# A change to a kernel

A Trainium2 kernel in raw Bass. Each change is traced through the code before it is run; then its result is given, and at the end why.

## The inputs

From the reference program:

~~~python
D_MODEL = 1024
BATCH = 1
SEQ = 1024
DEPTH = 2
GRID_W = 64
CTX_LEN = 256
EPS = 1e-6
F_GROUPS = 4
F_GDIM = 64
F_WIDTH = F_GROUPS * F_GDIM
NA_HEADS = 8
HEAD_DIM = 64
NA_WIDTH = NA_HEADS * HEAD_DIM
NA_WIN_R = 8
NA_WIN_C = 16
ATTN_SCALE = HEAD_DIM ** -0.5
ROPE_BASE = 10000.0
ROPE_HALF = HEAD_DIM // 2
ROPE_PER_AXIS = HEAD_DIM // 4
CONV_WIDTH = 256
CONV_K = 3
N_BRANCH = 3
COL_F = 0
COL_Q = COL_F + F_WIDTH
COL_K = COL_Q + NA_WIDTH
COL_V = COL_K + NA_WIDTH
COL_CX = COL_V + NA_WIDTH
COL_CB = COL_CX + CONV_WIDTH
COL_CC = COL_CB + CONV_WIDTH
COL_G = COL_CC + CONV_WIDTH
IN_WIDTH = COL_G + N_BRANCH * D_MODEL
N_EXPERTS = 16
N_GROUPS = 4
EXPERTS_PER_GROUP = N_EXPERTS // N_GROUPS
TOPK_GROUPS = 1
TOP_K = 2
D_EXPERT = 512
MOE_BLOCK = 128
kernel_name = 'hybrid_fourier_na_conv_grouped_moe_dit'
_drawn_inputs = setup_inputs
def setup_inputs(seed: int = 0) -> dict:
    key = jax.random.key(seed)
    ks = jax.random.split(key, 24)
    D = D_MODEL
    def nrm(k, shape, scale):
        return jax.random.normal(k, shape, jnp.float32) * scale
    return {
        'x': nrm(ks[0], (BATCH, SEQ, D), 1.0),
        'c': nrm(ks[1], (BATCH, D), 1.0),
        'ctx': nrm(ks[2], (BATCH, CTX_LEN, D), 1.0),
        'c_ctx': nrm(ks[3], (D,), 1.0),
        'ada_w': nrm(ks[4], (DEPTH, D, 6 * D), 0.5 * D ** -0.5),
        'ada_b': nrm(ks[5], (DEPTH, 6 * D), 0.02),
        'norm1_g': 1.0 + nrm(ks[6], (DEPTH, D), 0.05),
        'w_in': nrm(ks[7], (DEPTH, D, IN_WIDTH), D ** -0.5),
        'qn_g': 1.0 + nrm(ks[8], (DEPTH, HEAD_DIM), 0.05),
        'kn_g': 1.0 + nrm(ks[9], (DEPTH, HEAD_DIM), 0.05),
        'rpb': nrm(ks[10], (DEPTH, NA_HEADS, 2 * NA_WIN_R - 1, 2 * NA_WIN_C - 1), 0.2),
        'conv_w': nrm(ks[11], (DEPTH, CONV_K, CONV_WIDTH), CONV_K ** -0.5),
        'w_f': nrm(ks[12], (DEPTH, F_WIDTH, D), F_WIDTH ** -0.5),
        'w_na': nrm(ks[13], (DEPTH, NA_WIDTH, D), NA_WIDTH ** -0.5),
        'w_cv': nrm(ks[14], (DEPTH, CONV_WIDTH, D), CONV_WIDTH ** -0.5),
        'w_o': nrm(ks[15], (DEPTH, D, D), D ** -0.5),
        'norm2_g': 1.0 + nrm(ks[16], (DEPTH, D), 0.05),
        'router_w': nrm(ks[17], (D, N_EXPERTS), D ** -0.5),
        'router_b': nrm(ks[18], (N_EXPERTS,), 0.01),
        'w1': nrm(ks[19], (DEPTH, N_EXPERTS, D, D_EXPERT), D ** -0.5),
        'w3': nrm(ks[20], (DEPTH, N_EXPERTS, D, D_EXPERT), D ** -0.5),
        'w2': nrm(ks[21], (DEPTH, N_EXPERTS, D_EXPERT, D), D_EXPERT ** -0.5),
    }
def setup_inputs(seed=0):
    import zlib
    import numpy as np
    out = dict(_drawn_inputs(seed))
    spreads = {}
    factors = {'qn_g': 5.909, 'kn_g': 5.512, 'rpb': 6.499}
    for name, (base, spread) in spreads.items():
        noise = np.random.default_rng([zlib.crc32(name.encode()), seed]).standard_normal(out[name].shape)
        drawn = base * np.exp(spread * noise) if base else spread * noise
        out[name] = __import__('jax').numpy.asarray(drawn.astype(out[name].dtype))
    for name, factor in factors.items():
        out[name] = (out[name] * factor).astype(out[name].dtype)
    return out
~~~

## The kernel

This version passes the check below. Parts that the changes do not touch are left out, as marked.

~~~python
import concourse.bass as bass
from concourse import mybir
from contextlib import ExitStack
import numpy as np
F32 = mybir.dt.float32
F32R = mybir.dt.float32r
I32 = mybir.dt.int32
ALU = mybir.AluOpType
ACT = mybir.ActivationFunctionType
AX = mybir.AxisListType
P = 128
D = 1024
DEPTH = 2
SEQ = 1024
CTX = 256
GRID_W = 64
# ... lines 17 to 31 left out
BLOCK_R, BLOCK_C = 8, 16
# ... lines 33 to 38 left out
EXP = 16
GROUPS = 4
DE = 512
# ... lines 42 to 59 left out
A_H = A_X + NT * D
# ... lines 61 to 65 left out
A_W13 = A_H
# ... lines 67 to 69 left out
    def __init__(self, sem, base=0):
        self.sem, self.base, self.n = sem, base, 0
# ... lines 72 to 77 left out
def hybrid_backbone(nc, a, out):
    with ExitStack() as es:
# ... lines 80 to 82 left out
        banks = [w[:, 512 * i:512 * i + 512] for w in wide for i in range(2)]
# ... lines 84 to 94 left out
        state = dict(
# ... lines 96 to 99 left out
            acc=nc.dram_tensor("acc", [TOK + P, D], F32).ap(),
            q_rows=nc.dram_tensor("q_rows", [TOK, NAW], F32).ap(),
            k_rows=nc.dram_tensor("k_rows", [TOK, NAW], F32).ap(),
            x_rows=nc.dram_tensor("x_rows", [TOK, D], F32).ap(),
# ... lines 104 to 114 left out
        def sem(name):
            n = names["used"]
            names["used"] += 1
            assert n < STAGE_SEMS
            return stage_semaphores.enter_context(
                nc.semaphore(f"{name}_{names['stage']}", num=sets[names["stage"] % 2][n]))
# ... lines 121 to 133 left out
        def place(at, *dims, dtype=F32):
            skip = at % 8
            start, n = at - skip, int(np.prod(dims)) + skip
            assert start + n <= ARENA
            if (start, n, dtype) not in placed:
                kind = "part" if dtype == F32R else "place"
                placed[start, n, dtype] = nc.alloc_sbuf_tensor_at(f"{kind}_{start}_{n}", [P, n], dtype,
                                                                  offset=arena_base + 4 * start)
            return shaped(placed[start, n, dtype][:, skip:n], dims)
        def part(at, *dims):
            return place(at, *dims, dtype=F32R)
        state["part"] = part
        state["sem"], state["place"], state["clear_last"] = sem, place, clear_last
# ... lines 147 to 162 left out
PLAN_BEFORE = 97
# ... lines 164 to 176 left out
def split_product(pe, out, left, right, first, last):
    pe.matmul(out, left[0], right[0], start=first, stop=False)
    pe.matmul(out, left[0], right[1], start=False, stop=False)
    return pe.matmul(out, left[1], right[0], start=False, stop=last)
# ... lines 181 to 187 left out
def apart(eng, passed):
    eng.sem_inc(passed, 1)
# ... lines 190 to 194 left out
        sem = s["sem"]
# ... lines 196 to 199 left out
        layer, chunk = divmod(self.chunks[i], self.CH)
# ... lines 201 to 222 left out
            dve.tensor_copy(self.rows[32 * j:32 * j + 2], self.s["banks"][6][32 * j:32 * j + 2, :])\
# ... lines 224 to 233 left out
        layer, chunk = divmod(self.chunks[i], self.CH)
        dve.wait_ge(self.turned, i + 1)
        at = V_ADAB + layer * 48 + 4 * chunk
# ... lines 237 to 251 left out
def arrive_and_project(s, layer, last):
    nc, sem, place, part, vec, mod, banks = (s[k] for k in ("nc", "sem", "place", "part", "vec", "mod", "banks"))
    HI, LO, U = part(A_H, NT, KD, P), part(A_X, NT, KD, P), place(A_U, NT, F_WIDTH)
    X, XN = place(A_H, NT, D), place(A_X, NT, D)
# ... lines 256 to 258 left out
    at = A_ATT
# ... lines 260 to 272 left out
    at = A_ATT + 26624
# ... lines 274 to 295 left out
    def wait_rows(eng, v, w, halves=2):
# ... lines 297 to 320 left out
    else:
        s_y, s_go = [sem(f"y_loaded_{t}") for t in range(5)], sem("adds_passed")
# ... lines 323 to 327 left out
    with nc.Block() as block:
        @block.sync
        def _(sp):
# ... lines 331 to 353 left out
            else:
# ... lines 355 to 357 left out
                for t in range(NT):
                    if t >= 5:
                        sp.wait_ge(s_y[t % 5], 16)
                    sp.dma_start(XN[:, t], s["acc"][t * P:(t + 1) * P]).then_inc(s_y[t % 5], 16)
# ... lines 362 to 486 left out
        def _(act):
            def round_weights(c, k):
                if k == 0:
                    act.wait_ge(s_w[c], 16)
                act.activation(whi[c][:, k], raw[c][:, k], ACT.Copy).then_inc(s_whi, 1)
# ... lines 492 to 496 left out
            def measure(t):
                if layer:
                    act.wait_ge(s_up, t + 1)
                    act.dma_start(s["x_rows"][t * P:(t + 1) * P], X[:, t]).then_inc(s_xst[t % 4], 16)
                    to = XN[:, t]
                else:
# ... lines 503 to 505 left out
                    to = junk
                act.activation(to, X[:, t], ACT.Square, accum_out=sq[:, t:t + 1]).then_inc(s_x2, 1)
# ... lines 508 to 510 left out
            def copy_turned(t):
                if layer:
                    act.wait_ge(s_xst[t % 4], 16 * (t // 4 + 1))
                for h in range(2):
                    act.wait_ge(s_turn, 2 * t + h + 1)
                    act.activation(HI[:, t, 4 * h:4 * h + 4].rearrange("p a b -> p (a b)"),
                                   banks[4 + 2 * (t % 2) + h][:], ACT.Copy).then_inc(s_hi, 1)
            def copy_f(t):
                n = place_of[F, t]
                act.wait_ge(s_mm, n + 1)
                act.activation(U[:, t], banks[n % 4][:, 0:256], ACT.Copy).then_inc(s_free, 1)
            def copy_v(t):
# ... lines 523 to 526 left out
                act.activation(res[t % 4], banks[n % 4][:], ACT.Copy).then_inc(s_vc, 1)
# ... lines 528 to 582 left out
            for m, (c, t) in enumerate(second):
                if c == Q and t < KD:
                    round_weights(K, t)
                if c == K and 4 <= t < 8:
                    if t == 4:
                        act.wait_ge(s_ahead[0], 16)
                    for k in (2 * t - 8, 2 * t - 7):
                        act.activation(chi[0][:, k], craw[:, 0, k], ACT.Copy).then_inc(s_chi, 1)
# ... lines 591 to 598 left out
        def _(dve):
# ... lines 600 to 603 left out
            def update(t):
                dve.wait_ge(s_y[t % 5], 16 * (t // 5 + 1))
# ... lines 606 to 767 left out
    for (at, tiles, n), rows, c0 in zip(SERIES, (twice, sums[:, FOLD2:FOLD], odd), (0, SEQ // 8, SEQ // 4)):
# ... lines 769 to 772 left out
def conv_branch(s, layer, last):
    nc, sem, place, vec, banks = s["nc"], s["sem"], s["place"], s["vec"], s["banks"]
    part = s["part"]
# ... lines 776 to 782 left out
    at = A_ATT + 4096 + 512
# ... lines 784 to 797 left out
    s_x, s_g, s_u, s_y = sem("conv_x"), sem("conv_gate"), sem("conv_u"), sem("conv_y")
# ... lines 799 to 806 left out
    with nc.Block() as block:
# ... lines 808 to 853 left out
        def _(act):
            for k in range(KD):
                act.activation(whi[1][:, k], wb[:, 1, k], ACT.Copy).then_inc(s_whi, 1)
            for n, (j, (t0, tn, _)) in enumerate(work):
# ... lines 858 to 860 left out
                act.activation(xc[n % 2][:, 0:tn], banks[3 * (n % 2)][:, 0:tn], ACT.Copy).then_inc(s_x, 1)
                multiplied(act, n, 1)
                act.activation(YC[:, j, t0:t0 + tn], banks[3 * (n % 2) + 1][:, 0:tn], ACT.Copy).then_inc(s_g, 1)
            act.wait_ge(s_g, len(work))
        @block.vector
        def _(dve):
            for k in range(KD):
                dve.wait_ge(s_whi, k + 1)
                dve.tensor_tensor(wlo[1][:, k], wb[:, 1, k], whi[1][:, k].bitcast(F32), ALU.subtract).then_inc(s_wlo, 1)
# ... lines 870 to 873 left out
            dve.tensor_tensor(odd, U[:, 0:FOLD], U[:, FOLD:NTX], ALU.subtract).then_inc(s_fold, 1)
# ... lines 875 to 882 left out
            done = Count(s_y)
            for n, (j, (t0, tn, off)) in enumerate(work):
                for q in range(3):
                    if q == 2:
                        dve.wait_ge(s_x, n + 1)
                        multiplied(dve, n, 2)
                        if n == NW:
                            dve.wait_ge(s_y, done.now())
# ... lines 891 to 901 left out
                for t0, tn, off in segs:
                    w = [vec[:, V_CONV + layer * 6 + j * 3 + i:V_CONV + layer * 6 + j * 3 + i + 1] for i in range(3)]
                    yy = y[:, t0:t0 + tn]
                    if done.n:
                        dve.wait_ge(s_y, done.now())
                    done.up(dve.tensor_scalar(yy, u[:, off:off + tn], w[0], None, ALU.mult))
                    for i in (1, 2):
                        dve.wait_ge(s_y, done.now())
                        done.up(dve.scalar_tensor_tensor(yy, u[:, off + i:off + i + tn], w[i], yy,
                                                         ALU.mult, ALU.add))
                    dve.wait_ge(s_y, done.now())
# ... lines 913 to 916 left out
            dve.wait_ge(s_y, done.now())
def fourier_branch(s, layer, last):
    nc, sem, place, banks = s["nc"], s["sem"], s["place"], s["banks"]
    U, FT = place(A_U, NT, F_WIDTH), place(A_FT, 2, TOK)
    H = SEQ // 2
    at = A_R
# ... lines 923 to 928 left out
    at = A_R + 16384
# ... lines 930 to 935 left out
    with nc.Block() as block:
# ... lines 937 to 983 left out
        def _(act):
# ... lines 985 to 995 left out
            for ct in range(2):
                act.wait_ge(s_mm, 3 + ct)
                act.activation(mid[:, ct:ct + 1], banks[ct][:, 0:1], ACT.Copy).then_inc(s_mid, 1)
                act.wait_ge(s_fm, ct + 1)
                act.activation(odd[ct], banks[5 + 2 * ct][:, 0:H], ACT.Copy).then_inc(s_odd, 1)
            if not last:
                for i in range(4):
                    act.wait_ge(s_mm, 5 + i)
                    act.activation(ab[:, i, 0:CTX], banks[i][:, 0:CTX], ACT.Copy).then_inc(s_ab, 1)
                act.wait_ge(s_ab, 12)
        @block.vector
        def _(dve):
            for ct in range(2):
# ... lines 1009 to 1011 left out
                dve.tensor_tensor(FT[:, ct, H + 1:SEQ], banks[4 + 2 * ct][:, H - 1:0:-1], odd[ct][:, H - 1:0:-1],
                                  ALU.subtract).then_inc(s_f, 1)
# ... lines 1014 to 1021 left out
    place = s["place"]
# ... lines 1023 to 1034 left out
def load_bias_rows(s, sp, layer, pair, k, loaded):
    to = attention_inputs(s)[2][(pair * 6 + k) % 3]
    for h in range(2):
        c0 = h * (LOCAL + CTX)
        sp.dma_start(to[:, c0:c0 + LOCAL], s["a"]["bias"][layer, pair, k, :, h]).then_inc(loaded, 16)
def attention(s, layer, last):
    nc, sem, place, banks, wide, ident = s["nc"], s["sem"], s["place"], s["banks"], s["wide"], s["ident"]
    ATT = place(A_ATT, PAIRS, TOK)
    at = A_R
# ... lines 1044 to 1053 left out
    at = A_QK + 2 * TOK + 3 * BIAS_SLOT
# ... lines 1055 to 1097 left out
    with nc.Block() as block:
# ... lines 1099 to 1147 left out
        def _(pe):
# ... lines 1149 to 1220 left out
            done, turns = 0, 0
            for step, (what, i, half) in enumerate(steps):
# ... lines 1223 to 1225 left out
                if done:
                    pe.wait_ge(s_bi, 2 * done)
# ... lines 1228 to 1249 left out
        def _(dve):
# ... lines 1251 to 1280 left out
            def copy_turned(n):
                w = 512 if local(n) else CTX
                dve.wait_ge(s_t[1], n + 1)
                if n >= 2:
                    dve.wait_ge(s_pv, n - 1)
                dve.tensor_copy(pt[n % 2][:, 512:512 + w], banks[5][:, 0:w]).then_inc(s_c[1], 1)
            def normalise(n):
# ... lines 1288 to 1291 left out
                if local(n):
                    rb, cb = divmod(j, 4)
                    to = ATT[:, pair, 0:SEQ].rearrange("p (r c) -> p r c", c=GRID_W)
                    to = to[:, BLOCK_R * rb:BLOCK_R * (rb + 1), BLOCK_C * cb:BLOCK_C * (cb + 1)]
# ... lines 1296 to 1320 left out
        def _(act):
            def copy_queries(pair, half, turns):
                act.wait_ge(s_kt, 2 * turns + 1)
                if not half:
                    act.activation(QT[pair % 2][:, 0:SEQ], wide[0][:], ACT.Copy).then_inc(s_qc, 1)
                elif last:
                    act.sem_inc(s_qc, 1)
                else:
                    act.activation(QT[pair % 2][:, SEQ:TOK], banks[0][:, 0:CTX], ACT.Copy).then_inc(s_qc, 1)
# ... lines 1330 to 1335 left out
            def copy_first(n):
# ... lines 1337 to 1340 left out
                act.activation(pt[n % 2][:, 0:w], banks[4][:, 0:w], ACT.Copy).then_inc(s_c[0], 1)
            def copy_rest(n):
                c = slice(0, 3 * P) if local(n) else slice(2 * P, 3 * P)
                act.wait_ge(s_t[2], n + 1)
                act.activation(pt[n % 2][:, 8 * P + c.start:8 * P + c.stop], banks[6][:, c], ACT.Copy).then_inc(s_c[2], 1)
# ... lines 1346 to 1364 left out
    at, n = q * KD + sum(BRANCH_KS[:q]), KD + BRANCH_KS[q]
# ... lines 1366 to 1369 left out
def gates_and_merge(s, layer, last):
    nc, sem, place, banks, part = s["nc"], s["sem"], s["place"], s["banks"], s["part"]
    ATT, FT, YC = place(A_ATT, PAIRS, TOK), place(A_FT, 2, TOK), place(A_YC, 2, TOK)
    HI, LO = part(A_H, NT, KD, P), part(A_X, NT, KD, P)
    MERGED = merged_rows(s, last)
    branches = [(FT, 2), (ATT, 4), (YC, 2)]
    at = A_R + KD * TOK
# ... lines 1377 to 1436 left out
    with nc.Block() as block:
# ... lines 1438 to 1515 left out
        def _(act):
            def round_weights(i, q):
                act.wait_ge(s_w[q], i * 16 + 16)
                act.activation(whi[q], wb[q][:, 0:KD], ACT.Copy).then_inc(s_whi, 1)
                if q < whole:
                    act.activation(bhi[q], pairs_of(wb[q][:, KD:]), ACT.Copy).then_inc(s_bhi, 1)
# ... lines 1522 to 1525 left out
            def body(i, b, final, modulate):
                for n, (q, span) in enumerate(work):
# ... lines 1528 to 1536 left out
                    if final and (q, span) == (2, 0):
                        act.wait_ge(s_wo, 16)
                        for k in range(WO_AHEAD):
                            act.activation(ohi[:, k], wo[:, k], ACT.Copy).then_inc(s_ohi, 1)
                    if final and (q, span) == (2, 1):
                        act.wait_ge(s_mg, 2 + (KD - 1) * 2 * NS + NS + 1)
                        act.activation(m0hi, MERGED[:, :, 0:P], ACT.Copy).then_inc(s_m0hi, 1)
# ... lines 1544 to 1551 left out
            for q in range(whole):
                for k in range(branches[q][1]):
                    act.activation(high(q, k), branches[q][0][:, k, 0:SEQ], ACT.Copy).then_inc(s_shi, 1)
            chunks(act, body)
        @block.vector
        def _(dve):
            def leave_weights(i, q):
                dve.wait_ge(s_whi, i * 3 + (q + 1))
                dve.tensor_tensor(wlo[q], wb[q][:, 0:KD], whi[q].bitcast(F32), ALU.subtract).then_inc(s_wlo, 1)
# ... lines 1561 to 1576 left out
            def keep_mods(i, b, q):
                done = i * 3 + (3 * b + q + 1)
                dve.wait_ge(s_sum, done)
# ... lines 1580 to 1586 left out
            def body(i, b, final, modulate):
                for n, (q, span) in enumerate(work):
# ... lines 1589 to 1596 left out
                    if q == 0:
                        to = MERGED[:, bass.ds(i + b, 1), t0:t0 + tn].rearrange("p o n -> p (o n)")
                    else:
                        c = b * 2 * NS + n - NS
                        to = prod[c % 2][:, 0:tn]
# ... lines 1602 to 1606 left out
                    if final and (q, span) == (2, 0):
                        for k in range(WO_AHEAD):
                            dve.wait_ge(s_ohi, k + 1)
                            dve.tensor_tensor(olo[:, k], wo[:, k], ohi[:, k].bitcast(F32), ALU.subtract).then_inc(s_olo, 1)
                    if final and (q, span) == (2, 1):
                        dve.wait_ge(s_m0hi, 1)
                        dve.tensor_tensor(m0lo, MERGED[:, :, 0:P], m0hi.bitcast(F32), ALU.subtract).then_inc(s_m0lo, 1)
# ... lines 1614 to 1618 left out
            for q in range(whole):
                for k in range(branches[q][1]):
                    dve.wait_ge(s_shi, 2 * q + k + 1)
                    dve.tensor_tensor(src_lo[q][:, k, 0:SEQ], branches[q][0][:, k, 0:SEQ], high(q, k).bitcast(F32),
                                      ALU.subtract).then_inc(s_slo, 1)
# ... lines 1624 to 1640 left out
        def _(pool):
# ... lines 1642 to 1645 left out
            def body(i, b, final, modulate):
                for n, (q, span) in enumerate(work):
# ... lines 1648 to 1653 left out
                    to = MERGED[:, bass.ds(i + b, 1), t0:t0 + tn].rearrange("p o n -> p (o n)")
                    apart(pool, s_pool)
                    pool.tensor_tensor(to, to, prod[c % 2][:, 0:tn], ALU.add).then_inc(s_mg, 1)
# ... lines 1657 to 1661 left out
        mm = pe.matmul(bank[:, j * P:(j + 1) * P], col.broadcast_to([P, P]), s["ident"][:], start=True, stop=True)
    return mm
def mix_and_route(s, layer, last):
    nc, sem, place, vec, mod, banks, part = (s[k] for k in ("nc", "sem", "place", "vec", "mod", "banks", "part"))
    NQ = NTX if last else NT
    NW = 1 if last else 2
    MERGED, MLO, MHI = merged_rows(s, last), part(A_R, KD, SEQ if last else TOK), part(A_H, NT, KD, P)
    at = A_R + KD * TOK
# ... lines 1670 to 1677 left out
    at = A_R + KD * TOK + 8192
# ... lines 1679 to 1691 left out
        at, size = free[0], int(np.prod(dims))
        free[0] += (size + 7) // 8 * 8
        return place(at, *dims)
    S, M, OH = ([cell(*dims) for _ in range(2)] for dims in ((2, EXP), (2, EXP), (2, 2 * EXP)))
# ... lines 1696 to 1700 left out
    nb, acc, nbr, cmp, cols, before = cell(8), cell(EXP), cell(EXP), cell(EXP), cell(8), cell(EXP)
# ... lines 1702 to 1722 left out
    w2 = place(A_W13 + 32768, 2, DE // P, D)[:, 0]
    s_w0 = sem("w13_loaded")
    s["first_w2"] = s["lasting_sem"]("first_w2_loaded")
# ... lines 1726 to 1746 left out
    with nc.Block(no_gpsimd_drain=True) as block:
        @block.sync
        def _(sp):
# ... lines 1750 to 1773 left out
            for t in range(NQ):
# ... lines 1775 to 1782 left out
                to = s["out"][0] if last else s["x_rows"]
                sp.dma_start(to[t * P:(t + 1) * P], X[t % 3]).then_inc(s_xst[t % 3], 16)
# ... lines 1785 to 1803 left out
            sp.dma_start(w2, s["a"]["w2"][layer, 0]).then_inc(s["first_w2"], 16)
# ... lines 1805 to 1920 left out
        def _(act):
            def round_weights(h, k):
                if h and k % 4 == 0:
                    act.wait_ge(s_w[k // 4], 16)
                act.activation(whi[h][:, k], wo[h][:, k], ACT.Copy).then_inc(s_whi, 1)
            def round_merged(t):
                act.activation(MHI[:, t], MERGED[:, :, t * P:(t + 1) * P], ACT.Copy).then_inc(s_mhi, 1)
            def copy_turned(t):
                for h in range(2):
                    act.wait_ge(s_tn, 2 * t + h + 1)
                    act.activation(HT2[t][:, 4 * h:4 * h + 4].rearrange("p a b -> p (a b)"), banks[4 + h][:], ACT.Copy)\
                        .then_inc(s_tc, 1)
            def copy_parts(t):
# ... lines 1934 to 1936 left out
                act.activation(parts[t % 2], banks[6][:, P + t % 2 * P:P + t % 2 * P + P], ACT.Copy).then_inc(s_ptc, 1)
# ... lines 1938 to 1967 left out
            def round_first(i):
# ... lines 1969 to 1972 left out
                act.activation(fhi[:, at], fraw[:, at], ACT.Copy).then_inc(s_fhi, 1)
# ... lines 1974 to 2015 left out
        def _(dve):
# ... lines 2017 to 2070 left out
            def choose(p):
                to = OH[p % 2]
# ... lines 2073 to 2083 left out
                dve.tensor_tensor(M[p % 2].rearrange("p t e -> p (t e)"), to[:, 0], to[:, 1], ALU.add).then_inc(s_m, 1)
            def weigh(p):
                Sc, to = S[p % 2], OH[p % 2]
# ... lines 2087 to 2119 left out
            def leave_first(i):
                dve.wait_ge(s_fhi, i + 1)
                at = slice(i * QK, (i + 1) * QK)
                dve.tensor_tensor(flo[:, at], fraw[:, at], fhi[:, at].bitcast(F32), ALU.subtract).then_inc(s_flo, 1)
# ... lines 2124 to 2181 left out
            do(dve.tensor_copy(plan[:, PLAN_BEFORE + 2:PLAN_BEFORE + EXP + 1], before[0:1, 0:EXP - 1]))
# ... lines 2183 to 2189 left out
            for h in range(2):
                dve.wait_ge(s_fx, 2 * h + 2)
                at = slice(4 * h, 4 * h + 4)
                dve.tensor_tensor(xlo[:, at], xraw[:, at], xhi[:, at].bitcast(F32), ALU.subtract).then_inc(s_fxlo, 1)
# ... lines 2194 to 2196 left out
        def _(pool):
            def leave_merged(t):
                pool.wait_ge(s_mhi, t + 1)
                at = slice(t * P, (t + 1) * P)
                pool.tensor_tensor(MLO[:, :, at], MERGED[:, :, at], MHI[:, t].bitcast(F32), ALU.subtract)\
# ... lines 2202 to 2229 left out
def experts(s, layer, last):
    nc, sem, place, banks, part, vec = (s[k] for k in ("nc", "sem", "place", "banks", "part", "vec"))
    MAXB = ((SEQ if last else TOK) * 2 + EXP * (P - 1)) // P
    ROUNDS = MAXB // 2
    w13 = place(A_W13, 2, 2 * KD, DE)
    wlo, whi = part(A_W13, 2, 2 * KD, DE), part(A_W13 + 16384, 2, 2 * KD, DE)
    w2 = place(A_W13 + 32768, 2, DE // P, D)
    at = 0
    xb = [place(at + i * D, D) for i in range(2)]
    at += 2 * D
    xhi, xlo = [part(at + i * D, KD, P) for i in range(2)], [part(at + (2 + i) * D, KD, P) for i in range(2)]
    xraw = [place(at + (2 + i) * D, KD, P) for i in range(2)]
    at += 4 * D
    yb = [place(at + i * D, D) for i in range(2)]
    at += 2 * D
# ... lines 2245 to 2263 stand in the diff
    s_tx, s_xh, s_xl, s_h1, s_h3, s_sl, s_g = sem("slots_turned"), sem("slots_hi"), sem("slots_lo"), \
        sem("w1_product"), sem("w3_product"), sem("silu"), sem("gated")
    s_tg, s_gc, s_3c, s_done = sem("gated_turned"), sem("gated_copied"), sem("w3_product_copied"), sem("stores_done")
    s_y, s_yc, s_sp = sem("w2_product"), sem("y_copied"), sem("loads_passed")
# ... lines 2268 to 2279 left out
        return used
    def block_start(eng, n):
        return eng.value_load(plan[0:1, bass.ds(n + PLAN_START, 1)], min_val=0, max_val=EXP * CAP // P) * P
    with nc.Block(no_gpsimd_drain=True) as block:
# ... lines 2284 to 2291 stand in the diff
            if last:
                for h in range(2):
# ... lines 2294 to 2299 stand in the diff
                apart(sp, s_sp)
                load_w2(e)
            older = None
            for e in range(EXP):
                b = slot_of(e)
                if e >= 2:
                    before = sp.value_load(plan[0:1, PLAN_BEFORE + e:PLAN_BEFORE + e + 1], min_val=0, max_val=MAXB + 2)
# ... lines 2307 to 2309 left out
                for i in range(PIECES):
# ... lines 2311 to 2315 left out
                    if e >= 2:
                        sp.wait_ge(s_split, e * PIECES + i + 1)
                        if i % (PIECES // 2) == 0:
                            sp.wait_ge((s_h1, s_h3)[2 * i // PIECES], before + 1)
# ... lines 2320 to 2338 stand in the diff
                sp.dma_start(place(A_H, NT, D)[:, 0:NTX], s["x_rows"][0:SEQ].rearrange("(t p) d -> p t d", p=P))\
                    .then_inc(s_ahead[0], 16)
                for i, (c, n) in enumerate(((0, F_WIDTH), (3, NAW))):
# ... lines 2342 to 2354 stand in the diff
            pe.sem_inc(s_h3, 1)
            pe.sem_inc(s_y, 2)
            def turn_slots(half, b, n):
                if half == 0:
                    pe.wait_ge(s_xb[b], n // 2 * 16 + 16)
                pe.wait_ge(s_xh, n * 4 + (2 * half + 2))
                for j in range(4):
                    mm = pe.transpose(banks[half][:, j * P:(j + 1) * P],
                                      xb[b][:, (4 * half + j) * P:(4 * half + j + 1) * P], ident[:])
                mm.then_inc(s_tx, 1)
            def up(a, b, e, slot, between=None):
                for k in range(KD):
# ... lines 2367 to 2370 left out
                    mm = split_product(pe, banks[2 + a][:], (xhi[b][:, k, :], xlo[b][:, k, :]),
# ... lines 2372 to 2374 left out
            def turn_second():
                turn_slots(0, 1, 1)
                turn_slots(1, 1, 1)
            pe.sem_inc(s_tx, 2)
            up(0, 0, 0, slot_of(0))
# ... lines 2380 to 2390 stand in the diff
                pe.wait_ge(s_w2[1], odds)
                pe.wait_ge(s_gc, r * 2 + (b + 2))
                for h in range(2):
                    pe.wait_ge(s_yc, r * 4 + (2 * b + h + 1))
                    for k in range(4):
                        mm = pe.matmul(banks[6 + h][:], gt[:, k, :],
                                       w2[:, bass.ds(slot, 1), k, h * 512:(h + 1) * 512]
                                       .rearrange("p o n -> p (o n)"), start=k == 0, stop=k == 3)
                    mm.then_inc(s_y, 1)
            def body(r):
                experts_of = [pe.value_load(plan[0:1, bass.ds(r * 2 + (b + PLAN_EXPERT), 1)], min_val=0, max_val=EXP - 1)
                              for b in range(3)]
                slots = [pe.snap(slot_of(e), min_val=0, max_val=1) for e in experts_of]
                for b in range(2):
# ... lines 2405 to 2412 stand in the diff
                    down(r, b, experts_of[b])
            used = rounds(pe, body)
            R = pe.snap(used // 2)
            e = pe.value_load(plan[0:1, bass.ds(R * 2 + PLAN_EXPERT, 1)], min_val=0, max_val=EXP - 1)
            turn_gated(R, 0)
            down(R, 0, e)
            pe.wait_ge(s_h1, R * 2 + 2)
            pe.wait_ge(s_h3, R * 2 + 2)
            pe.wait_ge(s_y, R * 4 + 4)
            pe.sem_inc(s_h1, 2)
# ... lines 2423 to 2428 stand in the diff
                for n, (v, h) in enumerate(next_rows):
                    if n >= 2:
                        pe.wait_ge(s_bc, n - 1)
                    broadcast_columns(s, pe, norm_columns(s, layer + 1, v, 0, h), banks[6 + n % 2]).then_inc(s_b, 1)
                keep_turning(s, pe, banks[4], 14)
        @block.scalar
        def _(act):
# ... lines 2436 to 2442 stand in the diff
            act.sem_inc(s_tg, 1)
            act.sem_inc(s_ig[0], 16)
            act.sem_inc(s_ig[1], 16)
            act.wait_ge(s["tokens_sent"], 32 * ((SEQ if last else TOK) // P))
# ... lines 2447 to 2449 left out
            def copy_turned(half, b, n):
                act.wait_ge(s_tx, n * 2 + (half + 1))
                for to in (xraw[b], xhi[b]):
                    act.activation(to[:, 4 * half:4 * half + 4].rearrange("p a b -> p (a b)"), banks[half][:], ACT.Copy)\
                        .then_inc(s_xh, 1)
# ... lines 2455 to 2458 left out
            def copy_h3(n):
# ... lines 2460 to 2462 left out
                act.activation(h3, banks[3][:], ACT.Copy).then_inc(s_3c, 1)
            if last:
                for i in range(2):
                    b, at = slot_of(1), slice(i * PK, (i + 1) * PK)
                    act.wait_ge(s_w13[b][i], 16)
                    act.activation(whi[:, b, at], w13[:, b, at], ACT.Copy).then_inc(s_whi, 1)
            silu(0)
            copy_turned(0, 1, 1)
            copy_turned(1, 1, 1)
            load_tokens(togather[1], 3, s_ig[1])
            copy_h3(0)
            def load_to_add(r, b):
                act.wait_ge(s_add, r * 32 + (16 * b + 16))
                apart(act, s_done)
# ... lines 2477 to 2483 stand in the diff
                    act.wait_ge(s_y, r * 4 + (2 * b + h + 3))
                    act.activation(yb[b][:, h * 512:(h + 1) * 512], banks[6 + h][:], ACT.Copy, scale=weight[b])\
                        .then_inc(s_yc, 1)
            def body(r):
                for b in range(2):
                    act.wait_ge(s_xb[b], r * 16 + 32)
                    apart(act, s_done)
# ... lines 2491 to 2498 stand in the diff
            used = rounds(act, body)
            R = act.snap(used // 2)
            if not last:
                copy_gated(R, 0)
            load_to_add(R, 0)
            copy_y(R, 0)
            if not last:
                for n, (v, h) in enumerate(next_rows):
                    act.wait_ge(s_b, n + 1)
                    act.activation(norm_row(s, v, 0)[:, h * 512:(h + 1) * 512], banks[6 + n % 2][:], ACT.Copy)\
                        .then_inc(s_bc, 1)
            for b in range(2):
                act.wait_ge(s_ig[b], R * 16 + 32)
                act.wait_ge(s_xb[b], R * 16 + 32)
            apart(act, s_done)
        @block.vector
        def _(dve):
            dve.sem_inc(s_split, 2 * PIECES)
            def split_weights(e, n, i):
                b, at = slot_of(n), slice(i * PK, (i + 1) * PK)
# ... lines 2519 to 2521 left out
                dve.tensor_tensor(wlo[:, b, at], w13[:, b, at], whi[:, b, at].bitcast(F32), ALU.subtract)\
# ... lines 2523 to 2525 left out
            for i in range(1, PIECES):
                b, at = slot_of(0), slice(i * PK, (i + 1) * PK)
                dve.wait_ge(s_w13[b][i], 16)
                dve.tensor_tensor(wlo[:, b, at], w13[:, b, at], whi[:, b, at].bitcast(F32), ALU.subtract)\
                    .then_inc(s_split, 1)
            def leave_second():
                for half in range(2):
                    dve.wait_ge(s_xh, 2 * half + 10)
# ... lines 2534 to 2539 stand in the diff
                dve.wait_ge(s_whi, PIECES + i + 1)
# ... lines 2541 to 2553 stand in the diff
                apart(dve, s_tail)
                dve.tensor_copy(gt.rearrange("p a b -> p (a b)"), banks[4][:]).then_inc(s_gc, 1)
            if not last:
                raw_at, hi_at = w_rows_at()
                pieces = [(0, F_WIDTH, slice(0, KD))] + [(3, NAW, slice(k, k + 4)) for k in (0, 4)]
                for i, (c, n, ks) in enumerate(pieces):
                    raw, hi, lo = place(raw_at[c], KD, n), part(hi_at[c], KD, n), part(raw_at[c], KD, n)
                    dve.wait_ge(s_ahead[min(i, 1) + 1], 16)
                    if i == 1:
                        dve.wait_ge(s_room, 1)
                    dve.tensor_copy(hi[:, ks], raw[:, ks]).then_inc(s_nhi, 1)
                    dve.wait_ge(s_nhi, i + 1)
                    dve.tensor_tensor(lo[:, ks], raw[:, ks], hi[:, ks].bitcast(F32), ALU.subtract).then_inc(s_nlo, 1)
                dve.wait_ge(s_nlo, len(pieces))
# ... lines 2568 to 2574 left out
        def _(pool):
            pool.sem_inc(s_g, 1)
            pool.sem_inc(s_xl, 2)
            def leave_turned(half, b, n):
                pool.wait_ge(s_xh, n * 4 + (2 * half + 6))
                at = slice(4 * half, 4 * half + 4)
                pool.tensor_tensor(xlo[b][:, at], xraw[b][:, at], xhi[b][:, at].bitcast(F32), ALU.subtract)\
                    .then_inc(s_xl, 1)
            def gate(n):
# ... lines 2584 to 2589 stand in the diff
                    .then_inc(s_xb[b], 16)
            def gather(b, n):
                pool.wait_ge(s_ig[b], n // 2 * 16 + 16)
                gather_rows(b)
# ... lines 2594 to 2611 left out
            def add_block(r, b):
                if last:
                    pool.wait_ge(s_g2, 32)
                    for h in range(2):
                        pool.wait_ge(s_yc, r * 4 + (2 * b + h + 3))
                        apart(pool, s_pass)
# ... lines 2618 to 2620 left out
                else:
                    pool.wait_ge(s_yc, r * 4 + (2 * b + 4))
                pool.wait_ge(s_add, r * 32 + (16 * b + 32))
                apart(pool, s_pass)
# ... lines 2625 to 2630 stand in the diff
                    pool.wait_ge(s_tx, r * 4 + (2 * b + 6))
                    pool.wait_ge(s_ig[b], r * 16 + 48)
                    apart(pool, s_pass)
                    gather_rows(b)
# ... lines 2635 to 2640 stand in the diff
            apart(pool, s_pass)
def finish_adds(s, layer, last):
    nc = s["nc"]
    s_go = s["sem"]("adds_passed")
    with nc.Block() as block:
        @block.sync
        def _(sp):
# ... lines 2648 to 2650 left out
            apart(sp, s_go)
def _constants():
# ... lines 2653 to 2677 left out
    for first, step, tiles in ((0, 4, FOLD2), (2, 4, FOLD2), (1, 2, FOLD)):
        angle = 2 * np.pi * (np.outer(np.arange(tiles * P), np.arange(first, SEQ // 2, step)) % SEQ) / SEQ
        part = np.stack([np.cos(angle), np.sin(angle)])
        dft.append(part.reshape(2, tiles, P, -1).transpose(0, 2, 1, 3).reshape(2, P, -1))
# ... lines 2682 to 2725 left out
    for layer in range(DEPTH):
# ... lines 2727 to 2752 left out
    data = dict(
        x=arr("x"), ctx=arr("ctx"), vectors=vectors, consts=consts, routing=routing, info_rows=info_rows, info_empty=info_empty, trig=trig, dft=dft,
        ada_w=arr("ada_w").reshape(DEPTH, KD, P, 12, 512).transpose(0, 3, 2, 1, 4),
        w_rows=np.concatenate(rows, 2), w_conv=w_conv.reshape(DEPTH, P, 2, KD, 3 * P),
        w_gates=np.concatenate(parts, 3), bias=bias,
        w_o=arr("w_o").reshape(DEPTH, KD, P, 2, 512).transpose(0, 3, 2, 1, 4),
# ... lines 2759 to 2771 left out
~~~

## The check

Each version is built for the chip and then run in the instruction-level simulator with its race detector on. The run must end, and the outputs must be finite and agree with the reference within bounds. A version can fail by a data race, a semaphore race, a deadlock, NaN or inf, wrong values, a read of memory that it has not written, or a refusal by the build. The simulator fills memory that was never written with NaN and refuses most reads of bytes that still belong to an earlier tile.

## Change 1, to the kernel above

~~~diff
--- before.py
+++ after.py
@@ -2245,19 +2245,28 @@
     sl, h3, gt = place(at, DE), place(at + DE, DE), place(at + 3 * DE, 4, P)
     gl = h3
     g2 = [place(at + 2 * DE, DE), place(A_W13 + 40960, DE)]
+    glo, ghi = part(at + 3 * DE, 4, P), part(at + 2 * DE, 4, P)
+    down_raw, down_lo = place(A_W13 + 32768, DE // P, D), part(A_W13 + 32768, DE // P, D)
+    down_hi = part(A_W13 + 36864, DE // P, D)
+    half = [slice(h * 512, (h + 1) * 512) for h in range(2)]
+    COPIES = 1 if last else 2
     plan = s["plan"]
     ident = s["ident"]
     PIECES = 4
     PK = 2 * KD // PIECES
     s_w13 = [[sem(f"w13_loaded_{b}_{i}") for i in range(PIECES)] for b in range(2)]
-    s_w2 = [sem("w2_loaded_even"), sem("w2_loaded_odd")]
+    if last:
+        s_w2 = [sem("w2_loaded_even"), sem("w2_loaded_odd")]
+    else:
+        s_down = [sem(f"w2_half_loaded_{h}") for h in range(2)]
+        s_dhi, s_dsplit, s_glo = sem("w2_half_hi"), sem("w2_half_split"), sem("gated_lo")
     s_whi, s_split = sem("w13_hi"), sem("w13_split")
     s_xb = s["slots_loaded"]
     s_add = s["y_added"] = s["pool_dma_sem"]("y_added")
     s_ahead, s_free = [sem(f"next_{name}_loaded") for name in ("x", "f", "v")], sem("even_slot_passed")
     s_tail, s_sc, s_b, s_bc = sem("blocks_passed"), sem("scale1_done"), sem("norm_rows"), sem("norm_rows_copied")
     next_rows = [(v, h) for v in (2, 0, 1) for h in range(2)]
-    s_nhi, s_nlo, s_room = sem("next_hi"), sem("next_lo"), sem("even_w2_passed")
+    s_nhi, s_nlo, s_room = sem("next_hi"), sem("next_lo"), sem("products_passed")
     s_ig, s_is = ([sem(f"{name}_{q}") for q in range(2)] for name in ("tokens_to_load", "tokens_to_add"))
     togather, toadd = s["togather"], s["toadd"]
     weight = [t[:].bitcast(F32)[:, 1:2] for t in toadd]
@@ -2284,8 +2293,9 @@
         @block.sync
         def _(sp):
             s["clear_last"](sp)
-            for b in range(2):
-                sp.sem_inc(s_w2[b], 16)
+            if last:
+                for b in range(2):
+                    sp.sem_inc(s_w2[b], 16)
             sp.wait_ge(s["tokens_sent"], 32 * ((SEQ if last else TOK) // P))
             sp.dma_start(togather[1][:], s["slot_info"][bass.ds(block_start(sp, 1), P)])\
                 .then_inc(s["second_tokens"], 16)
@@ -2294,6 +2304,11 @@
                     sp.dma_start(g2[h], s["gain_rows"][3:4, h * 512:(h + 1) * 512].broadcast_to([P, DE])).then_inc(s_g2, 16)
             def load_w2(e):
                 sp.dma_start(w2[:, e % 2], s["a"]["w2"][layer, e]).then_inc(s_w2[e % 2], 16)
+            def load_down(e, before):
+                for h in range(2):
+                    sp.wait_ge(s_y, before * 2 + (h + 1))
+                    apart(sp, s_sp)
+                    sp.dma_start(down_raw[:, :, half[h]], s["a"]["w2"][layer, e, :, :, half[h]]).then_inc(s_down[h], 16)
             def follow_w2(e, before):
                 sp.wait_ge(s_w2[e % 2], 16 * (e // 2 + 1))
                 sp.wait_ge(s_y, before * 2 + 2)
@@ -2320,19 +2335,22 @@
                             apart(sp, s_sp)
                     sp.dma_start(w13[:, b, i * PK:(i + 1) * PK], s["a"]["w13"][layer, e, :, i * PK:(i + 1) * PK])\
                         .then_inc(s_w13[b][i], 16)
-                if e == 1:
+                if last and e == 1:
                     sp.wait_ge(s["first_w2"], 16)
                     sp.sem_inc(s_w2[0], 16)
                     sp.wait_ge(s_xb[1], 16)
                     load_w2(1)
-                if e >= 3:
+                if last and e >= 3:
                     follow_w2(e - 1, older)
+                if not last and e >= 2:
+                    load_down(e - 1, before)
                 if e >= 2:
                     older = before
-            follow_w2(EXP - 1, older)
+            if last:
+                follow_w2(EXP - 1, older)
             if not last:
                 done = sp.value_load(plan[0:1, PLAN_BEFORE + EXP:PLAN_BEFORE + EXP + 1], min_val=0, max_val=MAXB + 2)
-            if not last:
+                load_down(EXP - 1, done)
                 for s_product in (s_h1, s_h3):
                     sp.wait_ge(s_product, done + 1)
                     apart(sp, s_free)
@@ -2342,13 +2360,14 @@
                     sp.dma_start(place(w_rows_at()[0][c], KD, n),
                                  s["a"]["w_rows"][layer + 1, :, KS[c] * KD:KS[c] * KD + n * KD]
                                  .rearrange("p (k n) -> p k n", k=KD)).then_inc(s_ahead[1 + i], 16)
-                sp.wait_ge(s_y, done * 2 + 2)
-                sp.sem_inc(s_room, 1)
                 sp.wait_ge(s_ahead[0], 16)
             for b in range(2):
                 for i in range(PIECES):
                     sp.wait_ge(s_w13[b][i], 16 * (EXP // 2))
-                sp.wait_ge(s_w2[b], 16 * (EXP // 2 + 1))
+                if last:
+                    sp.wait_ge(s_w2[b], 16 * (EXP // 2 + 1))
+                else:
+                    sp.wait_ge(s_down[b], 16 * (EXP - 1))
         @block.tensor
         def _(pe):
             pe.sem_inc(s_h1, 1)
@@ -2380,11 +2399,23 @@
             up(1, 0, 0, slot_of(0), turn_second)
             def turn_gated(r, b):
                 pe.wait_ge(s_g, r * 2 + (b + 2))
-                pe.wait_ge(s_gc, r * 2 + (b + 1))
+                pe.wait_ge(s_gc, r * (2 * COPIES) + (b + 1) * COPIES)
                 for j in range(4):
                     mm = pe.transpose(banks[4][:, j * P:(j + 1) * P], gl[:, j * P:(j + 1) * P], ident[:])
                 mm.then_inc(s_tg, 1)
+            def down_split(r, b, e):
+                halves = [pe.snap(e * 2 + (h + 1)) for h in range(2)]
+                pe.wait_ge(s_glo, r * 2 + (b + 1))
+                for h in range(2):
+                    pe.wait_ge(s_dsplit, halves[h])
+                    pe.wait_ge(s_yc, r * 4 + (2 * b + h + 1))
+                    for k in range(4):
+                        mm = split_product(pe, banks[6 + h][:], (ghi[:, k, :], glo[:, k, :]),
+                                           (down_hi[:, k, half[h]], down_lo[:, k, half[h]]), k == 0, k == 3)
+                    mm.then_inc(s_y, 1)
             def down(r, b, e):
+                if not last:
+                    return down_split(r, b, e)
                 slot = pe.snap(e % 2, min_val=0, max_val=1)
                 evens, odds = pe.snap(e // 2 * 16 + 32), pe.snap((e + 1) // 2 * 16 + 16)
                 pe.wait_ge(s_w2[0], evens)
@@ -2405,8 +2436,11 @@
                     pe.wait_ge(s_xl, r * 4 + (2 * b + 4))
                     pe.wait_ge(s_sl, r * 2 + (b + 2))
                     up(0, 1 - b, experts_of[b + 1], slots[b + 1])
-                    turn_slots(0, b, r * 2 + (b + 2))
+                    if last:
+                        turn_slots(0, b, r * 2 + (b + 2))
                     turn_gated(r, b)
+                    if not last:
+                        turn_slots(0, b, r * 2 + (b + 2))
                     pe.wait_ge(s_3c, r * 2 + (b + 2))
                     up(1, 1 - b, experts_of[b + 1], slots[b + 1])
                     turn_slots(1, b, r * 2 + (b + 2))
@@ -2423,6 +2457,7 @@
             pe.sem_inc(s_h3, 2)
             pe.sem_inc(s_y, 4)
             if not last:
+                pe.sem_inc(s_room, 1)
                 pe.wait_ge(s_yc, R * 4 + 4)
                 apart(pe, s_tail)
                 pe.wait_ge(s_sc, 2)
@@ -2436,7 +2471,7 @@
             def load_tokens(to, n, loaded):
                 act.dma_start(to[:], s["slot_info"][bass.ds(block_start(act, n), P)]).then_inc(loaded, 16)
             act.sem_inc(s_sl, 1)
-            act.sem_inc(s_gc, 1)
+            act.sem_inc(s_gc, COPIES)
             act.sem_inc(s_3c, 1)
             act.sem_inc(s_yc, 2)
             act.sem_inc(s_xh, 8)
@@ -2477,7 +2512,8 @@
                 load_tokens(toadd[b], r * 2 + b, s_is[b])
             def copy_gated(r, b):
                 act.wait_ge(s_tg, r * 2 + (b + 2))
-                act.activation(gt.rearrange("p a b -> p (a b)"), banks[4][:], ACT.Copy).then_inc(s_gc, 1)
+                for to in (gt, ghi)[:COPIES]:
+                    act.activation(to.rearrange("p a b -> p (a b)"), banks[4][:], ACT.Copy).then_inc(s_gc, 1)
             def copy_y(r, b):
                 act.wait_ge(s_is[b], r * 16 + 32)
                 for h in range(2):
@@ -2491,8 +2527,11 @@
                     load_tokens(togather[b], r * 2 + (b + 4), s_ig[b])
                     load_to_add(r, b)
                     silu(r * 2 + (b + 1))
-                    copy_turned(0, b, r * 2 + (b + 2))
+                    if last:
+                        copy_turned(0, b, r * 2 + (b + 2))
                     copy_gated(r, b)
+                    if not last:
+                        copy_turned(0, b, r * 2 + (b + 2))
                     copy_h3(r * 2 + (b + 1))
                     copy_turned(1, b, r * 2 + (b + 2))
                     copy_y(r, b)
@@ -2534,6 +2573,13 @@
                     at = slice(4 * half, 4 * half + 4)
                     dve.tensor_tensor(xlo[1][:, at], xraw[1][:, at], xhi[1][:, at].bitcast(F32), ALU.subtract)\
                         .then_inc(s_xl, 1)
+            def split_down(e, n):
+                for h in range(2):
+                    dve.wait_ge(s_down[h], e * 16 + 16 * n)
+                    dve.tensor_copy(down_hi[:, :, half[h]], down_raw[:, :, half[h]]).then_inc(s_dhi, 1)
+                    dve.wait_ge(s_dhi, e * 2 + (2 * n + h + 1))
+                    dve.tensor_tensor(down_lo[:, :, half[h]], down_raw[:, :, half[h]],
+                                      down_hi[:, :, half[h]].bitcast(F32), ALU.subtract).then_inc(s_dsplit, 1)
             ahead = 2 * last
             for i in range(ahead):
                 b, at = slot_of(1), slice(i * PK, (i + 1) * PK)
@@ -2541,13 +2587,25 @@
                 dve.tensor_tensor(wlo[:, b, at], w13[:, b, at], whi[:, b, at].bitcast(F32), ALU.subtract)\
                     .then_inc(s_split, 1)
             leave_second()
+            if not last:
+                dve.wait_ge(s["first_w2"], 16)
+                for h in range(2):
+                    dve.tensor_copy(down_hi[:, :, half[h]], down_raw[:, :, half[h]]).then_inc(s_dhi, 1)
+                    dve.wait_ge(s_dhi, h + 1)
+                    dve.tensor_tensor(down_lo[:, :, half[h]], down_raw[:, :, half[h]],
+                                      down_hi[:, :, half[h]].bitcast(F32), ALU.subtract).then_inc(s_dsplit, 1)
             for i in range(ahead, PIECES):
                 split_weights(0, 1, i)
             with dve.Fori(2, EXP - 1, 2) as e:
                 for n in range(2):
+                    if not last:
+                        split_down(e - 1, n)
                     for i in range(PIECES):
                         split_weights(e, n, i)
             dve.wait_ge(s_split, (EXP + 2) * PIECES)
+            if not last:
+                split_down(EXP - 1, 0)
+                dve.wait_ge(s_dsplit, 2 * EXP)
             if last:
                 used = dve.value_load(plan[0:1, PLAN_USED:PLAN_USED + 1], min_val=1, max_val=MAXB)
                 dve.wait_ge(s_tg, used // 2 * 2 + 2)
@@ -2584,6 +2642,9 @@
                 pool.wait_ge(s_sl, n + 2)
                 pool.wait_ge(s_3c, n + 2)
                 pool.tensor_tensor(gl, h3, sl, ALU.mult).then_inc(s_g, 1)
+            def leave_gated(r, b):
+                pool.wait_ge(s_gc, r * 4 + (2 * b + 4))
+                pool.tensor_tensor(glo, gt, ghi.bitcast(F32), ALU.subtract).then_inc(s_glo, 1)
             def gather_rows(b):
                 pool.indirect_dma_start(out=xb[b], out_offset=None, in_=s["h2_rows"],
                                         in_offset=bass.IndirectOffsetOnAxis(togather[b][:, 0:1], 0))\
@@ -2625,6 +2686,8 @@
                 add_rows(b)
             def body(r):
                 for b in range(2):
+                    if not last:
+                        leave_gated(r, b)
                     leave_turned(0, b, r * 2 + (b + 2))
                     gate(r * 2 + (b + 1))
                     leave_turned(1, b, r * 2 + (b + 2))
@@ -2635,6 +2698,8 @@
                     add_block(r, b)
             used = rounds(pool, body)
             R = pool.snap(used // 2)
+            if not last:
+                leave_gated(R, 0)
             add_block(R, 0)
             pool.wait_ge(s_xl, R * 4 + 4)
             pool.wait_ge(s_g, R * 2 + 2)
~~~

### Trace

1. Hunks in order.
 - Names: `glo` on `gt`'s words, `ghi` on `g2[0]`'s; `down_raw`/`down_lo` at `A_W13+32768`, `down_hi` at `+36864`; the non-last layer swaps two `s_w2` semaphores for `s_down` (2), `s_dhi`, `s_dsplit`, `s_glo`.
 - sync: `s_w2` seeding only if last; `load_down`; calls in the expert loop and after it; `s_room` leaves sync; final waits.
 - tensor: `turn_gated` counts by `COPIES`; `down_split` on banks 6 and 7; `turn_slots(0)` moves behind `turn_gated`; PE raises `s_room`.
 - scalar: `s_gc` seed, two copies per gated block, matching reorder.
 - vector: `split_down`, expert 0's split, calls in the loop and tail.
 - gpsimd: `leave_gated` at the head of each block and in the tail.

2. Space and aliases. With `at = 8192`, `sl` is 8192..8703, `h3` 8704..9215, `ghi` 9216..9727, `gt`/`glo` 9728..10239. `g2` is loaded only under `if last:`, so `ghi` has no rival in layer 0. `down_raw` is 4·1024 = 4096 words, ending where `down_hi` begins, and `down_hi` ends at 40960. These are the old two w2 slots, so nothing grows. `half` becomes a list in the outer scope; `turn_slots`, `copy_turned` and `leave_turned` take `half` as a parameter, and `leave_second` binds it locally. No printed line is damaged.

3. Operands. `split_product` gets F32R left [128,128] and right [128,512] slices, out one 512-word bank, as one PSUM bank allows. The writers are ScalarE copies into `ghi`, VectorE into `down_hi` and `down_lo`, GpSimd into `glo`. GpSimd reads only SBUF (`gt`, `ghi`), so the Trainium skill's PSUM page, which bars GpSimd from PSUM, is respected. First reads: `down_raw` for expert 0 holds the load into `place(A_W13 + 32768, 2, ...)[:, 0]`, signalled by `first_w2`, which DVE awaits.

4. Is `down_hi` written too early? The old load of that slot waited `s_xb[1], 16`. DVE now writes it after `leave_second`, which waits `s_xh` 10 and 12. The seed is 8, so 10 needs `copy_turned(0,1,1)`, which needs `s_tx` from `turn_slots(0,1,1)`, which waits `s_xb[1]`. The old guard survives through that chain.

5. Counts on the w2 path. DVE, expert 0: `s_dhi` 1, 2; `s_dsplit` 1, 2. `Fori` e=2: `split_down(1, 0)` is expert 1, waiting `s_down[h] >= 16`, `s_dhi >= 3, 4`; `split_down(1, 1)` is expert 2, waiting 32 and 5, 6. At e=14 experts 13 and 14 are done, then `split_down(15, 0)` waits 240. That equals sync's final `16 * (EXP - 1)`, and `s_dsplit` ends at 32 = `2 * EXP`. PE waits `e*2 + h + 1`, which matches expert e's half h.

6. Can `load_down(e-1, before)` overwrite weights in use? `plan[PLAN_BEFORE + e]` is `before[e-2]`. It fits the printed `s_h1` wait of `before+1` if it counts blocks through expert e-2. `s_y` is seeded 2 and rises 2 per block, so half 0 of block `before-1` completes at `2*before+1` and half 1 at `2*before+2`. The waits are exactly these, and half h touches only columns `half[h]`. The PE product itself waited for both DVE writes, so the reload follows DVE's reads too. DVE's rewrite of `down_hi` follows the DMA, hence the same PE products.

7. What if expert e-2 has no blocks? Then `s_y` does not prove that its `split_down` ran. Sync has waited only for the w13 split of e-2, which DVE performs before the down split of e-2. A reload could then pass DVE's read. With layer 0's 1280 tokens choosing two experts, the mean is 160 per expert, and drawn normal weights spread the choice. An empty expert would be needed; the printed lines do not show one. This stays a small risk.

8. Deadlock by the new order? DVE runs w13 E, down E, w13 E+1. PE runs `up` for E's first block, then `down` of E-1's last, then perhaps `up` for E+1 before `down` of E. `up` of E needs w13 E, ahead of down E in DVE. `load_down(E)` needs `s_y` through E-1, which PE has then finished, and follows the w13 loads of E+1, which need only `s_h1`, `s_h3` through E-1 and earlier splits. DVE then proceeds to w13 E+1 in time for `up`. A single-block expert closes the same way.

9. Gated block n = 2r+b. Seed `s_gc` is 2; `turn_gated` waits 4r+2(b+1) = 2n+2, meaning copies of n-1 are done. First trip: 2; n=1: 4; the tail n=2R: 4R+2. `leave_gated` waits 4r+2b+4 = 2n+4, both copies of n. `s_glo` is n+1 afterwards and `down_split` waits r*2+b+1, the same.
 Overwrite of `gt`/`ghi` by block n+1: ACT waits `s_tg >= n+3`, raised by transposes issued after `down(n)`. The Trainium skill's TensorE page says matmuls start and complete in program order, so the products of n are finished, and through `s_glo` so is GpSimd. `glo` written over `gt` in place is the same element order.

10. Do the reorders cycle? Body n on PE: `up(0)` for n+1, `turn_gated(n)`, `turn_slots(0, n+2)`, `up(1)`, later `down(n)`. ACT: `silu(n+1)`, `copy_gated(n)`, `copy_turned(0)`, `copy_h3(n+1)`. GpSimd: `leave_gated(n)`, `leave_turned(0)`, `gate(n+1)`. `turn_gated(n)` needs `s_g >= n+2`, that is `gate(n)`, from the previous body. `leave_gated(n)` needs only `copy_gated(n)`. `down(n)` needs `s_glo`, already issued, and `add_block` comes after it. `copy_h3(n+1)` overwrites `gl` after ACT's wait on `s_tg`, so the transposes have read it. In the tail all three engines handle block 2R, with `leave_gated(R, 0)` before `add_block(R, 0)`. No cycle.

11. Banks. PE half h waits `s_yc >= 2n+h+1`; seed 2 plus copies of n-1 half h gives that value, so banks 6 and 7 are drained. Bank 4: the next transposes wait for both copies.

12. `s_room`. PE raises it after `s_y >= R*4+4`; 2R+1 blocks give 2+2(2R+1) = 4R+4. DVE awaits it after its last `split_down`, before writing the later `hi` pieces. It is now after all products, a later point than before. PE raises it ahead of its wait on `s_sc`, so DVE is not held by PE's later waits. `w_rows_at` is left out; the old guard covered the even w2 slot, and the new one covers it and the odd slot.

13. Semaphore budget: three more in layer 0's stage, against `STAGE_SEMS`, whose value is left out. Nothing printed shows an excess.

14. Weighing. No certain fault was met. The riskiest new access is the reload of `down_raw` over `down_lo`; it is closed by `sp.wait_ge(s_y, before * 2 + (h + 1))` together with PE's wait on `s_dsplit`, provided every expert has a block. The remaining doubts are an empty expert and the unseen semaphore limit. The forecast is that the version passes.

Verdict before the run: it passes the check (chance of passing: 80 in 100).

### Result

The version read memory that it had not written, or went out of bounds.

~~~text
RuntimeError: Attempt to read data for sbuf tensor place_43008_4096_99 (id: 72) accessed memory that's potentially conflicting with
  - place_43008_8192_8925 (line 140, 
~~~

## Trying a fix

The message says that a read through `place_43008_4096_99` met bytes belonging to `place_43008_8192_8925`; it is cut after that. `place` names a tensor by start and words: `down_raw` has 4 x 1024 = 4096, the two-slot w2 view 8192, both at `A_W13 + 32768`, likely 43008. `mix_and_route` loads expert 0's w2 through `[:, 0]` of the larger tensor. The change makes VectorE wait for `first_w2`, then read the same bytes through `down_raw` in its first `dve.tensor_copy`. The semaphore orders the accesses, but the tensors differ. A repair must have writer and reader share one tensor. Choosing the view at the load in `mix_and_route` does so and keeps the last layer's pair; later loads already use `down_raw`. `gt` and `ghi` are written and read under their own names.

~~~diff
--- before.py
+++ after.py
@@ -1721,5 +1721,5 @@
     s_sent, s_zero, s_w1 = s["pool_dma_sem"]("tokens_sent"), sem("no_tokens_before"), sem("w1_loaded")
     w13 = place(A_W13, 2, 2 * KD, DE)
-    w2 = place(A_W13 + 32768, 2, DE // P, D)[:, 0]
+    w2 = place(A_W13 + 32768, 2, DE // P, D)[:, 0] if last else place(A_W13 + 32768, DE // P, D)
     s_w0 = sem("w13_loaded")
     s["first_w2"] = s["lasting_sem"]("first_w2_loaded")
~~~

`place` caches by start, size and dtype, so layer 0's load and `down_raw` now share a tensor, while the last layer keeps its two slots. Bytes, shape, semaphore counts and space are unchanged. What remains is what the first fault hid: halves of `down_lo` written between unread halves of `down_raw`, an expert without blocks in front of a reload, and the new product order. The counts traced for nonempty experts close, so a pass is likelier than not. Chance of passing: 77 in 100.

The patched version passed the check.

The pass bears out that this read was refused because its writer used another tensor. In layer 0 the load moves the same bytes to the same address, so the program does what it did before and only the check is quieted. No order or overlap is given up. The start rests on the left-out `A_X` and `NT`, as "likely" marks. Naming `down_raw` in `experts` is the other place to mend; the patched version was not run on a chip.

## Why change 1 failed

The check refuses most reads of bytes last written under another tensor, this VectorE copy's among them, and `if (start, n, dtype) not in placed` makes a new tensor whenever the size differs. Before the change, `experts` took `w2` from the same `place` call as `mix_and_route`, so PE read the preloaded slot under the name that the load had written.

On a chip the same words would be read: the code gives the same addresses, and the Trainium skill's DMA page says a full 16 means all data landed. Only the checker objects (not run on a chip).

The trace in hindsight. Step 3 went wrong. It says "`down_raw` for expert 0 holds the load into `place(A_W13 + 32768, 2, ...)[:, 0]`", so it treated equal addresses as the same tensor. The key in the printed body of `place`, read together with the check's rule on bytes of an earlier tile, would have shown the mismatch.

Step 2 counted the 4096 words correctly but used them only for space. Step 14 named the reload as the riskiest access and missed this first read.

Step 7's concern, an expert with no blocks, stands as a possible ordering gap. The repair leaves those waits alone, so the patched version has it too; its pass shows only that the check did not report it there. Step 8 closes the order only for experts that have blocks: if expert E were empty, PE would issue `up` for E+1 before `down` of E-1, while VectorE splits the w13 of E+1 only after `split_down` of E, whose load waits for that `down`. Whether the plan can leave an expert empty, and what `up` waits for, stand in left-out lines. The counts in steps 5, 9 and 11 recount correctly.

To carry over. When a change reads a preloaded buffer through a new `place` call, compare the start, size and dtype with those of the call that wrote it: here a different size at the same start makes another tensor, and the simulator refuses the read.
